# A change to a kernel

A Trainium2 kernel in raw Bass. Each change is traced through the code before it is run; then its result is given, and at the end why.

## The inputs

From the reference program:

~~~python
D_MODEL = 1024
BATCH = 1
SEQ = 1024
DEPTH = 1
MIX_DIM = D_MODEL
RWKV_HEADS = 8
RWKV_HEAD_DIM = 64
RWKV_DIM = RWKV_HEADS * RWKV_HEAD_DIM
LORA_W = 64
LORA_A = 64
LORA_G = 128
DIFF_HEADS = 4
DIFF_HEAD_DIM = 64
DIFF_DIM = DIFF_HEADS * 2 * DIFF_HEAD_DIM
RWKV_COLS = 3 * RWKV_DIM + LORA_W + LORA_A + LORA_G
DIFF_COLS = 3 * DIFF_DIM
IN_COLS = RWKV_COLS + DIFF_COLS
Q_BLOCK = 128
D_FF = 2816
CONV_WIDTH = 3
DECAY_SCALE = math.exp(-0.5)
RWKV_LN_EPS = 64e-5
NORM_EPS = 1e-6
SUBLN_EPS = 1e-5
NEG_INF = -1e30
CHUNK = 64
HEAD_DIM = 64
H_FOX = 8
H_CHK = 8
W_FOX = H_FOX * HEAD_DIM
W_CHK = H_CHK * HEAD_DIM
LEFT_CHUNKS = 8
MAX_REL = 128
N_REL = 2 * MAX_REL + 1
N_BRANCH = 2
D_FF_2 = 4 * D_MODEL
EPS = 1e-6
NEG = -1e30
N_IN = 3 * W_FOX + H_FOX + 3 * W_CHK + N_BRANCH * D_MODEL
SPLITS = tuple(np.cumsum([W_FOX, W_FOX, W_FOX, H_FOX, W_CHK, W_CHK, W_CHK]).tolist())
_drawn_inputs = setup_inputs
def setup_inputs(seed=0):
    out = dict(first_inputs(seed))
    for name, value in second_inputs(seed + 1).items():
        if name != "x":
            out[name + "_2"] = value
    return out
def setup_inputs(seed=0):
    import zlib
    import numpy as np
    out = dict(_drawn_inputs(seed))
    spreads = {}
    factors = {'k_k': 8.0,
     'ln_x_b': 5.452,
     'lambda_q1': 8.0,
     'conv_b': 3.24,
     'norm1_2': 8.0,
     'rel_bias_2': 3.632,
     'norm2_2': 4.076,
     'final_norm_2': 2.673}
    for name, (base, spread) in spreads.items():
        noise = np.random.default_rng([zlib.crc32(name.encode()), seed]).standard_normal(out[name].shape)
        drawn = base * np.exp(spread * noise) if base else spread * noise
        out[name] = __import__('jax').numpy.asarray(drawn.astype(out[name].dtype))
    for name, factor in factors.items():
        out[name] = (out[name] * factor).astype(out[name].dtype)
    return out
~~~

## The kernel

This version passes the check below. Parts that the changes do not touch are left out, as marked.

~~~python
import math
from contextlib import ExitStack
from dataclasses import dataclass
import numpy as np
import concourse.bass as bass
from concourse import mybir
F32 = mybir.dt.float32
F32R = mybir.dt.float32r
ALU = mybir.AluOpType
ACT = mybir.ActivationFunctionType
AX_X = mybir.AxisListType.X
P = 128
T = 1024
D = 1024
KT = D // P
# ... lines 16 to 22 left out
FF_TILES = D_FF // P
# ... lines 24 to 72 left out
TILE_ORDER = [0, 4, 1, 5, 2, 6, 3, 7]
LAST_ORDER = [0, 3, 4, 5, 6, 1, 2, 7]
DOWN_PRODUCTS = ["P2", "P1", "P5", "P6", "P3", "P7", "P4"]
DOWN_BANK = {"P2": 4, "P5": 4, "P3": 4, "P1": 0, "P6": 0, "P7": 0, "P4": 0}
DOWN_OPENS = ("P2", "P1", "P5")
DOWN_TO = {"P2": (0, 0), "P1": (0, 0), "P6": (0, 1), "P5": (1, 1), "P7": (1, 1), "P3": (0, 1), "P4": (1, 0)}
# ... lines 79 to 108 left out
EIGHTH = T // 8
# ... lines 110 to 118 left out
class Steps:
    def __init__(self, sem, names):
        self.sem, self.names, self.at = sem, names, 0
        self.index = {name: k for k, name in enumerate(names)}
        assert len(self.index) == len(names)
    def start(self, eng):
        eng.sem_inc(self.sem, len(self.names))
    def done(self, instruction, name):
        assert self.names[self.at % len(self.names)] == name, (name, self.names[self.at % len(self.names)])
        self.at += 1
        instruction.then_inc(self.sem, 1)
    def wait(self, eng, name, j):
        eng.wait_ge(self.sem, j * len(self.names) + (len(self.names) + self.index[name] + 1))
    def wait_last(self, eng, names, j):
        if names:
            self.wait(eng, max(names, key=self.index.get), j)
    def wait_iterations(self, eng, j):
        eng.wait_ge(self.sem, j * len(self.names) + len(self.names))
def build_program(nc, a, out):
    ctx = ExitStack()
    with ctx:
# ... lines 140 to 143 left out
        def sem(name):
            return ctx.enter_context(nc.semaphore(name))
# ... lines 146 to 159 left out
        small = at("small", 206.75, [P, 64])
# ... lines 161 to 163 left out
        sq = at("sq", 192, [P, 2, T])
# ... lines 165 to 167 left out
        root = at("root", 200, [P, T // 4])
# ... lines 169 to 245 left out
        ps = ctx.enter_context(nc.psum_tensor("ps", [P, 8, HALF], F32))
# ... lines 247 to 355 left out
        x_sq = sem("x_sq")
# ... lines 357 to 359 left out
        ss_done = sem("ss_done")
        stat_root = sem("stat_root")
        spread_set = sem("spread_set")
        spread_done = sem("spread_done")
# ... lines 364 to 385 left out
        def split_hi(act, n, s, first=False):
# ... lines 387 to 389 left out
            nc.scalar.activation(wh[:, s, :, :], wraw[:, s, :, :], ACT.Copy).then_inc(w_hi, 1)
# ... lines 391 to 422 left out
        def square_act(act, q, tile, part=slice(0, T)):
            if q >= 2:
                act.wait_ge(ss_done, q - 1)
            nc.scalar.activation(sq[:, q % 2, part], tile, ACT.Square).then_inc(x_sq, 1)
        def square_halves(act, q, half, waits):
            act.wait_ge(ss_done, q - 1)
            for h, (done, count) in enumerate(waits):
                act.wait_ge(done, count)
                ins = nc.scalar.activation(sq[:, q % 2, h * HALF:(h + 1) * HALF], half(h), ACT.Square)
            ins.then_inc(x_sq, 1)
        STAT_BANK = 4
        HALF_BANK = 5
        FIRST_COLS, SECOND_COLS = slice(0, EIGHTH), slice(EIGHTH, 2 * EIGHTH)
        QUARTERS = [slice(32 * q, 32 * q + 32) for q in range(4)]
        QUARTER_TOKENS = [slice(q * T // 4, (q + 1) * T // 4) for q in range(4)]
        ALL, FIRST, SECOND = slice(0, T), slice(0, HALF), slice(HALF, T)
        def half_sums(of, start, stop, bank, to):
            for j in range(4):
                mm = nc.tensor.matmul(ps[QUARTERS[j], bank, to], ones[:, :], of[:, j * EIGHTH:(j + 1) * EIGHTH],
                                      start=start, stop=stop)
            return mm
        def quarter_sums(of, start, stop):
            for q in range(4):
                mm = nc.tensor.matmul(ps[QUARTERS[q], STAT_BANK, 0:T // 4], ones[:, :], of[:, QUARTER_TOKENS[q]],
                                      start=start, stop=stop)
            return mm
        def square_sum_pe(pe, q):
            if q and q % KT == 0:
                pe.wait_ge(stat_root, q // KT)
            pe.wait_ge(x_sq, q + 1)
            quarter_sums(sq[:, q % 2, :], q % KT == 0, q % KT == KT - 1).then_inc(ss_done, 1)
        def first_half_square_sum_pe(pe, q):
            if q % KT == 0:
                pe.wait_ge(stat_root, q // KT)
            pe.wait_ge(x_sq, q + 1)
            half_sums(sq[:, q % 2, FIRST], q % KT == 0, q % KT == KT - 1, STAT_BANK, FIRST_COLS).then_inc(ss_done, 1)
        def post_sums_pe(pe, q, summed=KT - 1):
            pe.wait_ge(stat_root, q // KT)
            pe.wait_ge(ss_done, q + summed)
            quarter_sums(ss, True, False)
            if summed < KT - 1:
                pe.wait_ge(x_sq, q + KT - 1)
                quarter_sums(sq[:, 0, :], False, False).then_inc(ss_done, 1)
            pe.wait_ge(x_sq, q + KT)
            quarter_sums(sq[:, 1, :], False, True).then_inc(ss_done, 1)
        def first_half_sums_pe(pe, q):
            pe.wait_ge(ss_done, q + KT - 2)
            half_sums(ss[:, FIRST], True, False, HALF_BANK, FIRST_COLS)
            for m in (KT - 2, KT - 1):
                pe.wait_ge(x_sq, q + m + 1)
                half_sums(sq[:, m % 2, FIRST], False, m == KT - 1, HALF_BANK, FIRST_COLS).then_inc(ss_done, 1)
        spread = bank2(3)
        def spread_pe(pe, k):
            pe.wait_ge(rstd_ready, k + 1)
            for w, half in ((spread_even, 0), (spread_odd, 1)):
                for r in range(2):
                    mm = nc.tensor.matmul(ps[:, 6 + r, half * T // 4:(half + 1) * T // 4], w[ROWS[r], :], root[ROWS[r], :],
                                          start=True, stop=True)
            mm.then_inc(spread_done, 1)
        def spread_half_pe(of, half, row):
            rows = ROWS[row]
            for w, j in ((spread_even, 2 * row), (spread_odd, 2 * row + 1)):
                mm = nc.tensor.matmul(ps[:, 6 + half, j * EIGHTH:(j + 1) * EIGHTH], w[rows, :], of[rows, :],
                                      start=True, stop=True)
            return mm
        def rstd_copy_act(act, k):
            act.wait_ge(spread_done, k + 1)
            nc.scalar.activation(rstd[:, :], spread, ACT.Copy).then_inc(rstd_copied, 1)
        def square_sum_dve(dve, q, part=ALL):
            dve.wait_ge(x_sq, q + 1)
            if q % KT == 0:
                if q:
                    dve.wait_ge(stat_root, q // KT)
                nc.vector.tensor_copy(ss[:, part], sq[:, q % 2, part]).then_inc(ss_done, 1)
            else:
                dve.wait_ge(ss_done, q)
                nc.vector.tensor_tensor(ss[:, part], ss[:, part], sq[:, q % 2, part], ALU.add).then_inc(ss_done, 1)
        def prep_act(act, r, q, gain, ready, part=ALL):
            kt, tile = r % KT, src_first[r % 4] if r < KT else src[:, r % 2, part]
            act.wait_ge(ready[0], ready[1])
            nc.scalar.activation(xh[:, kt, part], tile, ACT.Identity, scale=col(gain, kt)).then_inc(x_hi, 1)
# ... lines 504 to 514 left out
        def stat_root_act(act, k, bank=STAT_BANK, part=slice(0, T // 4)):
            act.wait_ge(ss_done, KT * (k + 1))
            nc.scalar.activation(root[:, part], ps[:, bank, part], ACT.Sqrt, bias=small[:, 0:1], scale=1.0 / D)\
                .then_inc(stat_root, 1)
        def stat_reciprocal(dve, k, part=slice(0, T // 4)):
            dve.wait_ge(stat_root, k + 1)
            nc.vector.reciprocal(root[:, part], root[:, part]).then_inc(rstd_ready, 1)
# ... lines 522 to 582 left out
        out_act = Steps(sem("out_act"), ["square", "root", "ln0", "ln1", "hi"])
        out_dve = Steps(sem("out_dve"), ["sum", "mean", "center", "var", "rr", "norm", "gate0", "gate1"])
# ... lines 585 to 938 left out
        def ln_act(act, j):
            for h in range(2):
                out_pe.wait(act, f"tY{h}", j)
                out_act.done(fn_act(y_mix[:, h * HALF:(h + 1) * HALF], ps[:, out_bank(j) + 4 * h, :], ACT.Identity,
                                    bias=col("ln_x_b", j), scale=col("ln_x_w", j)), f"ln{h}")
# ... lines 944 to 1090 left out
        def center_dve(dve, j):
            tt = nc.vector.tensor_tensor
            rw_dve.wait(dve, "Y1", j)
            out_dve.done(nc.vector.tensor_reduce(y_mean[:, :, :], yb[:, :, :, :], AX_X, ALU.add), "sum")
            out_dve.wait(dve, "sum", j)
# ... lines 1096 to 1105 left out
        def scale_dve(dve, j):
            out_act.wait(dve, "root", j)
# ... lines 1108 to 1431 left out
        def d1_program_act(act):
# ... lines 1433 to 1446 left out
            def scale(b, n):
# ... lines 1448 to 1450 left out
            def square(b, n):
                d1_dve.wait(act, f"os{b}{n}", 0)
                if n or b:
                    d1_act.wait(act, f"sq{b}{n - 1}" if n else f"sq{b - 1}{TT - 1}", 0)
                d1_act.done(fn(sq_out[:, :], osb1[b % 2][:, n, :], ACT.Square, accum_out=osq1[b % 2][:, n:n + 1]), f"sq{b}{n}")
            def root(b):
                d1_act.wait(act, f"sq{b}{TT - 1}", 0)
# ... lines 1458 to 1518 left out
        def d1_program_dve(dve):
# ... lines 1520 to 1554 left out
            def normed(b):
                d1_act.wait(dve, f"root{b}", 0)
# ... lines 1557 to 1697 left out
        PAIRS, FOX_PAIRS = 8, 4
# ... lines 1699 to 2008 left out
        def q7_last_low(dve):
            n = unit2(Q2_LAST)
            dve.wait_ge(w_hi, n + 1)
            p7_pe.wait(dve, "P5", F1_PAIRS + Q2_PAIRS - 1)
            nc.vector.tensor_tensor(wl_last[:, :, :], w_last[:, :, :], wh_last[:, :, :].bitcast(F32),
                                    ALU.subtract).then_inc(w_lo, 1)
        def q7_outputs(dve, g, p):
# ... lines 2016 to 2019 left out
            p7_pe.wait(dve, "P2", j)
# ... lines 2021 to 2038 left out
        def round2(act, u):
# ... lines 2040 to 2044 left out
            if of_qk(u):
# ... lines 2046 to 2048 left out
                nc.scalar.activation(hs[:, k, :], st2[:, k, :], ACT.Copy).then_inc(hl_hi, 1)
# ... lines 2050 to 2161 left out
        def a2_bias_loads(sp, b):
            j = b % FOX_PAIRS
            for m in range(2):
                row = (cneg_d[2 * j + m:2 * j + m + 1, :] if b < FOX_PAIRS else rel_d[2 * j + m:2 * j + m + 1])
                if b < FOX_PAIRS:
                    sp.dma_start(bias2[:, m, :], bass.AP(tensor=row.tensor, offset=row.offset, ap=[[0, P], [1, T]]))\
                        .then_inc(a2_bias, 16)
                else:
                    for q in range(0, P, REL_COPIES):
                        sp.dma_start(bias2[q:q + REL_COPIES, m, 0:BAND],
                                     bass.AP(tensor=row.tensor, offset=row.offset + (P - 1 - q),
# ... lines 2173 to 2200 left out
        down_added = sem("down_added")
# ... lines 2202 to 2226 left out
        out_stored = sem("out_stored")
        last_out = sem("last_out")
        rt_added = sem("rt_added")
        token_scaled = sem("token_scaled")
# ... lines 2231 to 2241 stand in the diff
        w7_act = Steps(sem("w7_act"), ["h01", "hA", "hB", "h6"])
        w7_dve = Steps(sem("w7_dve"), ["S1", "S2", "S3", "S4", "l01", "lA", "lB", "l6"])
        w7_loaded = [sem(f"w7_loaded{h}") for h in range(2)]
        t7_act = Steps(sem("t7_act"), ["raw", "h1", "h2", "h3", "h4"])
# ... lines 2246 to 2256 left out
        def post_scale(dve, kt, part=ALL):
            by = spread if part == ALL else ps[:, 6, :]
            nc.vector.tensor_tensor(y[:, kt, part], y[:, kt, part], by, ALU.mult).then_inc(scaled, 1)
        def post_add(dve, k, kt, gain, r0, q0, part=ALL):
# ... lines 2261 to 2263 left out
            dve.wait_ge(x_lo, r0 + kt - 1)
            dve.wait_ge(x_sq, q0 + kt - 1)
            dve.wait_ge(src_stored[s], 16 * ((r0 + 8 * k + kt) // 2))
            nc.vector.scalar_tensor_tensor(out=src[:, s, part], in0=y[:, kt, part], scalar=col(gain, kt),
# ... lines 2268 to 2273 stand in the diff
                if kt + 1 < KT:
                    if k == 0 and kt + 1 == KT - 1:
                        dve.wait_ge(evac_done, U_OUT + KT)
                    post_scale(dve, kt + 1, part)
                else:
                    dve.wait_ge(added, KT * (k + 1))
                    dve.wait_ge(x_hi, r0 + kt)
                    nc.vector.tensor_scalar(xh[:, kt, part], src[:, kt % 2, part], col(pre_gain, kt), None, ALU.mult)\
                        .then_inc(x_hi, 1)
# ... lines 2283 to 2288 stand in the diff
                    prep_act(act, r0 + kt, q0 + kt, pre_gain, (added, KT * k + kt + 1), part)
                else:
                    act.wait_ge(added, KT * (k + 1))
                    square_act(act, q0 + kt, src[:, kt % 2, part], part)
                ins = nc.scalar.activation(y[:, kt, part], src[:, kt % 2, part], ACT.Identity, scale=col(pre_gain, kt))
# ... lines 2294 to 2299 stand in the diff
                    sp.wait_ge(src_stored[s], 16 * 4)
            for kt in range(KT):
                if kt >= 2:
                    sp.wait_ge(added, KT * k + kt - 1)
                elif k:
                    h1_dve.wait(sp, f"r{KT - 2 + kt}", 0)
                sp.dma_start(hres[:, kt % 2, part], residual[kt][:, part]).then_inc(h_loaded[kt % 2], 16)
        def second_half_squares_act(act, m):
            if m < 4:
                act.wait_ge(down_added, down_added_by(down1, "P3", m))
            else:
                act.wait_ge(down_added, down_added_by(down1, "P7", m - 4))
            if m >= 2:
                h1_dve.wait(act, f"a{m - 2}", 0)
            h1_act.done(nc.scalar.activation(sq[:, m % 2, SECOND], y[:, m, SECOND], ACT.Square), f"q{m}")
        def second_half_sum_dve(dve, m):
            h1_act.wait(dve, f"q{m}", 0)
            if m == 0:
                dve.wait_ge(stat_root, 3)
                ins = nc.vector.tensor_copy(ss[:, SECOND], sq[:, 0, SECOND])
            else:
                h1_dve.wait(dve, f"a{m - 1}", 0)
                ins = nc.vector.tensor_tensor(ss[:, SECOND], ss[:, SECOND], sq[:, m % 2, SECOND], ALU.add)
            h1_dve.done(ins, f"a{m}")
        def second_half_sums_pe(pe):
            pe.wait_ge(down_added, down_added_by(down1, "P3"))
            h1_dve.wait(pe, f"a{KT - 1}", 0)
            h1_pe.done(half_sums(ss[:, SECOND], True, True, STAT_BANK, FIRST_COLS), "sum")
        def second_half_root_act(act):
            h1_pe.wait(act, "sum", 0)
            h1_act.done(nc.scalar.activation(root1[:, :], ps[:, STAT_BANK, FIRST_COLS], ACT.Sqrt,
                                             bias=small[:, 0:1], scale=1.0 / D), "root")
        def second_half_reciprocal_dve(dve):
            h1_act.wait(dve, "root", 0)
            h1_dve.done(nc.vector.reciprocal(root1[:, :], root1[:, :]), "rec")
        def second_half_spread_pe(pe):
            h1_dve.wait(pe, "rec", 0)
            h1_pe.done(spread_half_pe(root1, 1, 0), "spread0")
            h1_pe.wait(pe, "spread0", 0)
            h1_pe.done(spread_half_pe(root1, 1, 1), "spread")
        def second_half_loads(sp, kt):
            if kt >= 2:
                h1_dve.wait(sp, f"r{kt - 2}", 0)
# ... lines 2343 to 2345 left out
        def second_half_row_dve(dve, kt):
            s = kt % 2
            if kt == 0:
                h1_pe.wait(dve, "spread", 0)
            h1_dve.done(nc.vector.tensor_tensor(y[:, kt, SECOND], y[:, kt, SECOND], ps[:, 7, :], ALU.mult), f"m{kt}")
            h1_dve.wait(dve, f"m{kt}", 0)
            if kt >= 2:
                h1_dve.wait(dve, f"l{kt - 2}", 0)
                h1_act.wait(dve, f"s{kt - 2}", 0)
            dve.wait_ge(h_loaded[s], 16 * (4 + kt // 2 + 1))
            dve.wait_ge(src_stored[s], 16 * ((16 + kt) // 2))
            h1_dve.done(nc.vector.scalar_tensor_tensor(
                out=src[:, s, SECOND], in0=y[:, kt, SECOND], scalar=col("ln_ffn_post", kt), in1=hres[:, s, SECOND],
                op0=ALU.mult, op1=ALU.add), f"r{kt}")
        def second_half_lo_dve(dve, kt):
            h1_act.wait(dve, f"x{kt}", 0)
            h1_dve.done(nc.vector.scalar_tensor_tensor(
                out=xl[:, kt, SECOND], in0=src[:, kt % 2, SECOND], scalar=col("norm1_2", kt),
                in1=xh[:, kt, SECOND].bitcast(F32), op0=ALU.mult, op1=ALU.subtract), f"l{kt}")
        def second_half_dve(dve, kt):
            second_half_row_dve(dve, kt)
            if kt:
                second_half_lo_dve(dve, kt - 1)
        def second_half_act(act, kt):
            tile = src[:, kt % 2, SECOND]
            h1_dve.wait(act, f"r{kt}", 0)
            h1_act.done(nc.scalar.activation(xh[:, kt, SECOND], tile, ACT.Identity, scale=col("norm1_2", kt)), f"x{kt}")
            nc.scalar.activation(y[:, kt, SECOND], tile, ACT.Identity, scale=col("norm1_2", kt))
            h1_act.done(nc.scalar.activation(sq1[:, kt, FIRST], tile, ACT.Square), f"s{kt}")
            act.dma_start(residual[kt][:, SECOND], tile).then_inc(src_stored[kt % 2], 16)
        def second_half_square_sums(pe, kts):
            for kt in kts:
                h1_act.wait(pe, f"s{kt}", 0)
                mm = half_sums(sq1[:, kt, FIRST], kt == 0, kt == KT - 1, STAT_BANK, SECOND_COLS)
            h1_pe.done(mm, f"p{kts[-1]}")
        def second_half_products(pe, u, bank, after):
            for kt in range(KT):
                h1_dve.wait(pe, f"l{kt}", 0)
                if kt == 0:
                    pe.wait_ge(w_lo, U_FA + u + 1)
                    pe.wait_ge(evac_done, U_FA + u - 1)
                    pe.wait_ge(down_added, down_added_by(down1, "P4", bank))
                half_tile(bank, u, kt, SECOND)
                if kt in after:
                    after[kt](pe)
        def first_half_spread_pe(pe):
            pe.wait_ge(rstd_ready, 4)
# ... lines 2393 to 2405 stand in the diff
                                      start=kt == 0 and k == 0, stop=kt == KT - 1 and k == 2)
            return mm
        def first_half_units(pe):
            for kt in range(KT):
                first_half_square_sum_pe(pe, 32 + kt)
                if kt == 0:
                    for b in (0, 2):
                        pe.wait_ge(down_added, down_added_by(down1, "P4", b))
                pe.wait_ge(x_lo, 16 + kt + 1)
# ... lines 2415 to 2423 stand in the diff
            if name == "P4" and d.last:
                return d.last[c if c < 4 else c - 4]
            return (d.later if d.later and i >= 4 else d.homes)[i % 4]
        def down_kts(d, i):
            return d.kts[d.steps[i][1]]
        def down_weight_loads(d, i):
            return {"P5": 1 if d.tokens else 2, "P6": 1 if d.tokens else 0}.get(d.steps[i][0], 1)
        def down_loaded_by(d, i):
            s = i % 4
            whole = sum(16 * (1 + down_weight_loads(e, j)) for e in downs[:downs.index(d)] for j in range(s, len(e.steps), 4))
            return whole + sum(16 * (1 + down_weight_loads(d, j)) for j in range(s, i + 1, 4))
        def down_done_by(d, i, b=3):
            return 4 * (d.first + i) + b + 1
        def down_added_by(d, name, b=3):
            return 28 * downs.index(d) + 4 * DOWN_PRODUCTS.index(name) + b + 1
        def down_sums_by(d, i):
            return d.sums + sum(name in d.summed for name, _ in d.steps[:i + 1])
        def down_weight(d, k, h, c):
            r = (k * sum(d.kts) + sum(d.kts[:c])) * P
            return d.weights[r:r + d.kts[c] * P, h * HALF:(h + 1) * HALF].rearrange("(k p) n -> p k n", p=P)
        def down_load(sp, d, i):
            name, c = d.steps[i]
            n, home, loaded = d.kts[c], down_home(d, i), g_loaded[i % 4]
            if name == "P4" and d.last:
                if c < 3:
                    sp.wait_ge(loaded, down_loaded_by(d, i - 4))
                    sp.wait_ge(down_done, down_done_by(d, d.steps.index(("P6", len(d.kts) - 1))))
# ... lines 2451 to 2459 left out
            k = sum(d.kts[:c])
# ... lines 2461 to 2464 left out
            elif name != "P6":
                sp.dma_start(home.d_raw[:, 0:n, :], down_weight(d, *d.raw[name], c)).then_inc(loaded, 16)
            if name == ("P6" if d.tokens else "P5"):
                sp.dma_start(d.kept2[c][:, 0:n, :], down_weight(d, 1, 1, c)).then_inc(loaded, 16)
        def down_weight_source(d, i):
# ... lines 2470 to 2472 left out
            return {"P6": d.kept2 if d.tokens else d.kept1, "P5": d.kept1 if d.tokens else d.kept2}[name][c] \
                if name in ("P6", "P5") else down_home(d, i).d_raw
        def down_sums_dve(dve, d, i):
# ... lines 2476 to 2482 left out
            if name == "P5":
# ... lines 2484 to 2488 left out
            elif name == "P6":
                dve.wait_ge(g_sum, down_sums_by(d, d.steps.index(("P5", c))))
# ... lines 2491 to 2500 left out
        def down_hi_act(act, d, i):
            n, home = down_kts(d, i), down_home(d, i)
            act.wait_ge(g_loaded[i % 4], down_loaded_by(d, i))
            g_act.done(nc.scalar.activation(home.f_hi[:, 0:n, :], home.f_raw[:, 0:n, :], ACT.Copy), "f")
            if d.steps[i][0] in d.summed:
                act.wait_ge(g_sum, down_sums_by(d, i))
            g_act.done(nc.scalar.activation(home.d_hi[:, 0:n, :], down_weight_source(d, i)[:, 0:n, :], ACT.Copy), "d")
# ... lines 2508 to 2512 left out
        def down_prepare_dve(dve, d, i):
            down_sums_dve(dve, d, i)
            down_lo_dve(dve, d, i)
# ... lines 2516 to 2534 left out
        def down_products(pe, d, i, between={}):
            name, c = d.steps[i]
            down_ready_pe(pe, d, i)
            for b in range(4):
                if b in between:
                    between[b](pe)
                if c == 0 and name in DOWN_BEFORE:
                    pe.wait_ge(down_added, down_added_by(d, DOWN_BEFORE[name], b))
# ... lines 2543 to 2550 left out
        def down_sum_done(eng, d, name, b):
            last = len(d.steps) - 1
            if name == "P4":
# ... lines 2554 to 2556 left out
        def down_ends(d):
            return {i: name for i, (name, c) in enumerate(d.steps) if c == len(d.kts) - 1 and name != "P4"}
        def feature_add(dve, d, name, b):
# ... lines 2560 to 2568 stand in the diff
                ins = nc.vector.tensor_tensor(part, bank, part, ALU.add)
            ins.then_inc(down_added, 1)
        def token_add(dve, d, name, b):
            row, h = DOWN_TO[name]
            down_sum_done(dve, d, name, b)
            part = yo[:, 4 * row + b, h * HALF:(h + 1) * HALF]
            bank, scale = ps[:, DOWN_BANK[name] + b, :], token_s2[:, 4 * row + b:4 * row + b + 1]
            if name in ("P2", "P6", "P5"):
                ins = nc.vector.tensor_scalar(part, bank, scale, None, ALU.mult)
            else:
                if name == "P4":
                    dve.wait_ge(rt_added, rt_added_by(KT - 1))
                else:
                    dve.wait_ge(down_added, down_added_by(d, {"P1": "P2", "P7": "P5", "P3": "P6"}[name], b))
                ins = nc.vector.scalar_tensor_tensor(out=part, in0=bank, scalar=scale, in1=part, op0=ALU.mult, op1=ALU.add)
            ins.then_inc(down_added, 1)
        def root_table_act(act):
            nc.scalar.activation(small[:, 6:7], small[:, 0:1], ACT.Sqrt, bias=small[:, 0:1], scale=1.0 / D)\
                .then_inc(root_table, 1)
        def first_half_squares_act(act, m):
            q, b = 24 + m, m % 4
            act.wait_ge(ss_done, q - 1)
            if m < 4:
                act.wait_ge(down_added, down_added_by(down1, "P1", b))
                tile = y[:, m, FIRST]
            else:
# ... lines 2595 to 2600 stand in the diff
            t1, t2, t3, t4 = (sums1[:, j, 1, :] for j in range(4))
            tt = nc.vector.tensor_tensor
            ff1_dve.wait(dve, "m", 2 * k + 1)
            if k:
# ... lines 2605 to 2618 left out
        def turn_residual(pe, kt):
            pe.wait_ge(h_loaded[kt % 2], 16 * 20)
            if kt < 2:
                pe.wait_ge(down_added, down_added_by(down2, "P3"))
# ... lines 2623 to 2628 left out
        def add_residual(dve, kt):
            dve.wait_ge(rt_turned, kt + 1)
            dve.wait_ge(down_added, down_added_by(down2, "P3"))
# ... lines 2632 to 2640 left out
        def last_token_add(dve):
            dve.wait_ge(gain_loaded, 16)
            for m in range(TT + 1):
                if 4 <= m < TT:
                    token_add(dve, down2, "P4", m - 4)
                if m:
                    t = m - 1
                    dve.wait_ge(out_stat, 2 * m)
                    nc.vector.reciprocal(token_rstd[:, t:t + 1], token_ss[:, t:t + 1]).then_inc(out_row, 1)
# ... lines 2650 to 2653 left out
        def token_roots_act(act):
            for m in range(TT):
                if m < 4:
                    act.wait_ge(rt_added, rt_added_by(KT - 1))
                else:
                    act.wait_ge(down_added, down_added_by(down2, "P4", m - 4))
# ... lines 2660 to 2662 left out
                nc.scalar.activation(token_ss[:, m:m + 1], token_ss[:, m:m + 1], ACT.Sqrt, bias=small[:, 0:1],
                                     scale=1.0 / D).then_inc(out_stat, 1)
# ... lines 2665 to 2670 left out
        down1 = Down(down_steps(kts1), kts1, 0, 0, False, a["w_down"], act1_d,
                     {"P2": 0, "P3": 1, "P1": 2, "P5": 3, "P6": 4, "P7": 5, "P4": 6},
                     {"P2": (1, 0), "P1": (0, 0), "P5": (0, 1), "P7": (1, 1), "P3": (1, 0), "P4": (1, 1)}, ("P5", "P6", "P7", "P3"),
# ... lines 2674 to 2687 left out
        LAST1, TURNS = (d.steps.index(("P4", 0)) for d in downs)
        def x7_scale(act, k, ready):
            i, odd = k // 2, k % 2
            act.wait_ge(ready[0], ready[1])
            x7_act.done(nc.scalar.activation(x7_raw[i][:, odd:odd + 5:4, :],
                                             src[:, odd, :].rearrange("p (h n) -> p h n", h=2), ACT.Identity,
                                             scale=col("norm2_2", TILE_ORDER[k])), f"a{odd}")
# ... lines 2695 to 2709 left out
        def w7_load(sp, p):
# ... lines 2711 to 2713 left out
            else:
                p7_pe.wait(sp, "P4", PAIR0 + p - 2)
# ... lines 2716 to 2801 left out
        def pair_sums(dve, p, what):
            row, half, bank, part, name, copy, last = {
# ... lines 2804 to 2810 left out
        def pair_squares(dve, p, row):
            if p == 0:
                dve.wait_ge(src_stored[row], 16 * 20)
# ... lines 2814 to 2837 left out
        def token_sums(pe):
            pe.wait_ge(evac_done, U_UP2)
            pe.wait_ge(ss_done, 47)
            pe.wait_ge(x_sq, 48)
# ... lines 2842 to 2846 left out
        def token_scales(dve):
# ... lines 2848 to 2851 left out
            nc.vector.reciprocal(token_s2[:, :], token_s2[:, :]).then_inc(token_scaled, 1)
# ... lines 2853 to 2881 left out
        def r7_load_second(sp, g, p):
            if p == 1:
                sp.wait_ge(w_lo, g.units)
            elif p > 1:
                p7_pe.wait(sp, "P4", g.first + p - 2)
            sp.dma_start(r7_raw2[p % 2][:, :, :, :].rearrange("p a k c -> p (a k) c"),
                         g.weights(p, 1)).then_inc(w7_loaded[p % 2], 16)
        def r7_load_first(sp, g, p):
            if p:
                p7_pe.wait(sp, "P2", g.first + p - 1)
# ... lines 2892 to 2895 left out
        def r7_sums(dve, g, p):
# ... lines 2897 to 2903 left out
            if p:
                p7_pe.wait(dve, "P5", g.first + p - 1)
# ... lines 2906 to 2986 left out
        def r7_outputs(dve, g, p):
# ... lines 2988 to 2991 left out
            p7_pe.wait(dve, "P2", g.first + p)
# ... lines 2993 to 2999 left out
        def r7_scale(dve, g, p, x):
# ... lines 3001 to 3005 left out
            row = "gv".index(x)
# ... lines 3007 to 3017 left out
        def ff1_tap(act, t, x):
# ... lines 3019 to 3024 left out
            ff1_act.done(nc.scalar.activation(cb[:, r, :], ub[:, r, 2:T + 2], ACT.Identity,
                                              scale=col("conv_w", 2 * 2 * FF_TILES + F1_TILE[t] + FF_TILES * r),
                                              bias=col("conv_b", F1_TILE[t] + FF_TILES * r)), f"c{x}")
# ... lines 3028 to 3056 left out
        def _(sp):
# ... lines 3058 to 3132 left out
            p7_pe.wait(sp, "P2", last)
# ... lines 3134 to 3137 left out
            p7_pe.wait(sp, "P5", last)
            down_load(sp, down1, 1)
            down_load(sp, down1, 2)
            p7_pe.wait(sp, "P4", last)
# ... lines 3142 to 3166 left out
            sp.dma_start(small[0:FOX_HEADS, 5:6], a["forget_bias"]).then_inc(fa_loaded, 16)
# ... lines 3168 to 3184 left out
            for p in range(Q2_PAIRS):
# ... lines 3186 to 3188 left out
                else:
                    p7_pe.wait(sp, "P2", last)
# ... lines 3191 to 3214 left out
            p7_pe.wait(sp, "P4", last)
# ... lines 3216 to 3247 left out
            for p in range(PAIRS2):
                if p + 1 < PAIRS2:
                    w7_load(sp, p + 1)
                else:
                    p7_pe.wait(sp, "P4", PAIR0 + p - 1)
# ... lines 3253 to 3256 left out
            p7_pe.wait(sp, "P4", PAIR0 + PAIRS2 - 1)
# ... lines 3258 to 3278 left out
        def _(pool):
# ... lines 3280 to 3283 left out
            nc.gpsimd.memset(small[:, 0:1], NORM_EPS).then_inc(consts, 1)
            pool.wait_ge(consts, 3)
            nc.gpsimd.memset(small[:, 1:2], RWKV_LN_EPS).then_inc(consts, 1)
# ... lines 3287 to 3381 left out
        def _(act):
# ... lines 3383 to 3401 left out
            for u in range(FIRST1):
# ... lines 3403 to 3405 left out
                if u < 8:
                    if u >= 2:
                        act.wait_ge(hi_stored[s], 16 * (u // 2))
                    nc.scalar.activation(hs1[:, s, :], stage1[:, s, :], ACT.Copy).then_inc(hl1_hi, 1)
# ... lines 3410 to 3419 left out
            for kt in range(KT):
# ... lines 3421 to 3423 left out
                if kt < KT - 1:
                    act.wait_ge(mm_done, n + 1)
                    nc.scalar.activation(y[:, kt, :], bank2(n % 2), ACT.Copy).then_inc(evac_done, 1)
# ... lines 3427 to 3430 left out
            stat_root_act(act, 1)
            nc.scalar.activation(y[:, KT - 1, :], bank2((U_UP - 1) % 2), ACT.Copy).then_inc(evac_done, 1)
            split_hi(act, U_UP + 1, 1)
            post_norm_act(act, 0, 8, 16, "ln_ffn_pre")
            stat_root_act(act, 2)
# ... lines 3436 to 3453 left out
            for p in range(F1_PAIRS):
# ... lines 3455 to 3466 left out
                else:
                    down_hi_act(act, down1, 0)
# ... lines 3469 to 3472 left out
                else:
                    down_hi_act(act, down1, 1)
                r7_copies(act, ring1, p, "c21")
            ff1_tap(act, FF_TILES - 1, "g")
            down_hi_act(act, down1, 2)
            ff1_tap(act, FF_TILES - 1, "v")
            ff1_gelu(act, FF_TILES - 1)
            for i in range(3, LAST1 + 3):
                down_hi_act(act, down1, i)
                if i in (12, 13):
                    split_hi(act, U_FA + i - 12, i - 12)
                elif i == LAST1:
                    root_table_act(act)
                    for m in range(4):
                        second_half_squares_act(act, m)
                        first_half_squares_act(act, m)
                elif i == LAST1 + 1:
                    for m in range(4, KT):
# ... lines 3491 to 3503 stand in the diff
            second_half_act(act, 7)
            for m in (6, 7):
# ... lines 3506 to 3512 stand in the diff
            act.wait_ge(fa_dve, 2)
            nc.scalar.activation(fa_abs[:, :], fa[:, :], ACT.Abs).then_inc(fa_act, 1)
            act.wait_ge(fa_act, 1)
            nc.scalar.activation(fa_abs[:, :], fa_abs[:, :], ACT.Exp, scale=-1.0).then_inc(fa_act, 1)
            act.wait_ge(fa_act, 2)
            nc.scalar.activation(fa_abs[:, :], fa_abs[:, :], ACT.Ln, bias=ones[0:FOX_HEADS, 0:1]).then_inc(fa_act, 1)
            act.wait_ge(tri_made, 2)
            nc.scalar.activation(tri_r[:, :], tri[:, :], ACT.Copy).then_inc(a2_consts, 1)
            nc.scalar.activation(ident_r[:, :], ident[:, :], ACT.Copy).then_inc(a2_consts, 1)
# ... lines 3522 to 3532 left out
            for p in range(Q2_PAIRS):
# ... lines 3534 to 3544 left out
                else:
                    n = unit2(Q2_LAST)
                    act.wait_ge(w_loaded[n % 2], 8 * (n - n % 2) + 16)
                    nc.scalar.activation(wh_last[:, :, :], w_last[:, :, :], ACT.Copy).then_inc(w_hi, 1)
# ... lines 3549 to 3560 left out
            for m in range(KT):
# ... lines 3562 to 3567 left out
                nc.scalar.activation(xh2[:, m, :], merged[:, m % 2, :], ACT.Copy).then_inc(m_hi, 1)
# ... lines 3569 to 3740 left out
        def _(dve):
# ... lines 3742 to 3745 left out
            for k, w in enumerate((spread_even, spread_odd)):
                nc.vector.memset(w[:, :], 0.0).then_inc(spread_set, 1)
                dve.wait_ge(spread_set, 3 * k + 1)
                for r in range(2):
                    row = 64 * r + 32 * k
                    nc.vector.memset(w[row:row + 1, :], 1.0).then_inc(spread_set, 1)
# ... lines 3752 to 3762 left out
            nc.vector.tensor_copy(small[:, 2:3], ps[:, 4, 0:1]).then_inc(lam_dve, 1)
            dve.wait_ge(cols_ready, 16)
            for kt in range(KT + 1):
                s = kt % 2
                if kt < KT:
                    dve.wait_ge(xt_done, kt + 1)
                    if kt >= 4:
                        dve.wait_ge(x_lo, kt - 3)
                        dve.wait_ge(x_sq, kt - 3)
# ... lines 3772 to 3795 left out
            stat_reciprocal(dve, 2)
# ... lines 3797 to 3853 left out
            for i in range(3, LAST1 + 2):
                down_prepare_dve(dve, down1, i)
                if i == 5:
                    input_sums1(dve, FF_TILES // 2 - 1)
                if i - 2 in ends:
                    for b in range(4):
                        feature_add(dve, down1, ends[i - 2], b)
                        if ends[i - 2] == "P7" and b:
                            second_half_sum_dve(dve, 3 + b)
                if i == LAST1:
                    for m in range(4):
                        second_half_sum_dve(dve, m)
                        square_sum_dve(dve, 24 + m, FIRST)
            second_half_sum_dve(dve, KT - 1)
# ... lines 3868 to 3892 stand in the diff
            nc.vector.tensor_tensor(fa[:, :], ps[0:FOX_HEADS, 0:2, :].rearrange("p a n -> p (a n)"),
                                    rstd[0:FOX_HEADS, :], ALU.mult).then_inc(evac_done, 1)
            for s in range(2):
                dve.wait_ge(src_stored[s], 16 * 16)
            dve.wait_ge(fa_loaded, 16)
            dve.wait_ge(evac_done, U_FA + 1)
            nc.vector.tensor_scalar(fa[:, :], fa[:, :], small[0:FOX_HEADS, 5:6], None, ALU.add).then_inc(fa_dve, 1)
# ... lines 3900 to 3960 left out
            for k in range(KT):
# ... lines 3962 to 3965 left out
                if k >= 2:
                    dve.wait_ge(x_sq, 40 + k - 1)
# ... lines 3968 to 4048 left out
~~~

## The check

Each version is built for the chip and then run in the instruction-level simulator with its race detector on. The run must end, and the outputs must be finite and agree with the reference within bounds. A version can fail by a data race, a semaphore race, a deadlock, NaN or inf, wrong values, a read of memory that it has not written, or a refusal by the build. The simulator fills memory that was never written with NaN and refuses most reads of bytes that still belong to an earlier tile. The race detector takes semaphore waits and drains, with what follows from them, as order. Queue order serves between TensorE's matmuls and transposes, except in the row-tile case below; on another engine it does not order a compute instruction's write after an earlier compute instruction's read, whatever the distance. It also counts as data races, when nothing orders them, two engines on one PSUM bank and 32-partition quadrant, reads included; two matmuls from different row tiles of one tiling mode into one bank and quadrant; and two Pool instructions in which different Q7 cores both read or both write the same 16 partitions, the cores being counted from each operand's start partition. A wait on an engine's compute instruction covers its earlier compute instructions. Most reads of SBUF or PSUM bytes last written under another tensor's name are refused, padding included.

## Change 1, to the kernel above

~~~diff
--- before.py
+++ after.py
@@ -2231,11 +2231,11 @@
         g_loaded = [sem(f"g_loaded{s}") for s in range(4)]
         act2_stored = [sem(f"act2_stored{s}") for s in range(2)]
         h1_act = Steps(sem("h1_act"), [f"q{m}" for m in range(KT)] + ["root"] +
-                       [f"{x}{kt}" for kt in range(KT) for x in "xs"])
+                       [f"{x}{kt}" for kt in range(KT) for x in "xs"] + ["root2"])
         h1_dve = Steps(sem("h1_dve"), [f"a{m}" for m in range(KT)] + ["rec"] +
                        ["m0", "r0"] + [f"{x}{k}" for kt in range(1, KT) for x, k in (("m", kt), ("r", kt), ("l", kt - 1))] +
-                       [f"l{KT - 1}"])
-        h1_pe = Steps(sem("h1_pe"), ["sum", "spread0", "spread", "p3", "first0", "p7", "both0"])
+                       [f"l{KT - 1}", "rec2"])
+        h1_pe = Steps(sem("h1_pe"), ["sum", "spread0", "spread", "p3", "first0", "p7", "second0", "second1", "last0"])
         s1_dve = Steps(sem("s1_dve"), ["T1", "T3", "T2", "T4"])
         x7_act = Steps(sem("x7_act"), ["a0", "h0", "a1", "h1", "h23", "h456"])
         x7_dve = Steps(sem("x7_dve"), ["T1", "x0", "T2", "T4", "x1", "T3", "x23", "x456"])
@@ -2268,6 +2268,8 @@
                                            in1=hres[:, s, part], op0=ALU.mult, op1=ALU.add).then_inc(added, 1)
         def post_norm(dve, k, post_gain, r0, q0, pre_gain, part=ALL):
             dve.wait_ge(spread_done, 2 * k + 2)
+            if k:
+                dve.wait_ge(down_added, down_added_by(down1, "P4"))
             post_scale(dve, 0, part)
             for kt in range(KT):
                 post_add(dve, k, kt, post_gain, r0, q0, part)
@@ -2283,6 +2285,9 @@
                 if k and kt % 4 == 0:
                     h1_pe.wait(dve, f"p{kt + 3}", 0)
                 prep_dve(dve, r0 + kt, q0 + kt, pre_gain, part=part)
+                if k and kt == 3:
+                    h1_act.wait(dve, "root2", 0)
+                    h1_dve.done(nc.vector.reciprocal(root[:, SECOND_COLS], root[:, SECOND_COLS]), "rec2")
         def post_norm_act(act, k, r0, q0, pre_gain, part=ALL):
             for kt in range(KT):
                 if kt < KT - 1:
@@ -2294,6 +2299,10 @@
                 if kt == KT - 1:
                     t7_act.done(ins, "raw")
                 act.dma_start(residual[kt][:, part], src[:, kt % 2, part]).then_inc(src_stored[kt % 2], 16)
+                if k and kt == 2:
+                    h1_pe.wait(act, "p7", 0)
+                    h1_act.done(nc.scalar.activation(root[:, SECOND_COLS], ps[:, STAT_BANK, SECOND_COLS], ACT.Sqrt,
+                                                     bias=small[:, 0:1], scale=1.0 / D), "root2")
         def post_norm_loads(sp, k, part=ALL):
             if k == 0:
                 for s in range(2):
@@ -2393,13 +2402,18 @@
             h1_pe.done(spread_half_pe(root[:, FIRST_COLS], 0, 0), "first0")
             h1_pe.wait(pe, "first0", 0)
             spread_half_pe(root[:, FIRST_COLS], 0, 1).then_inc(spread_done, 1)
-        def both_halves_spread_pe(pe):
+        def next_second_half_spread_pe(pe, row):
+            if row == 0:
+                h1_dve.wait(pe, "rec2", 0)
+            else:
+                h1_pe.wait(pe, "second0", 0)
+            h1_pe.done(spread_half_pe(root[:, SECOND_COLS], 1, row), f"second{row}")
+        def next_first_half_spread_pe(pe):
             pe.wait_ge(rstd_ready, 5)
-            spread_half_pe(root[:, FIRST_COLS], 0, 0)
-            h1_pe.done(spread_half_pe(root[:, SECOND_COLS], 1, 0), "both0")
-            h1_pe.wait(pe, "both0", 0)
-            spread_half_pe(root[:, FIRST_COLS], 0, 1)
-            spread_half_pe(root[:, SECOND_COLS], 1, 1).then_inc(spread_done, 1)
+            h1_pe.wait(pe, "second1", 0)
+            h1_pe.done(spread_half_pe(root[:, FIRST_COLS], 0, 0), "last0")
+            h1_pe.wait(pe, "last0", 0)
+            spread_half_pe(root[:, FIRST_COLS], 0, 1).then_inc(spread_done, 1)
         def half_tile(bank, u, kt, part):
             for w, x, k in ((wh, xh, 0), (wh, xl, 1), (wl, xh, 2)):
                 mm = nc.tensor.matmul(ps[:, bank, :], w[:, u, kt, :], x[:, kt, part],
@@ -2415,9 +2429,11 @@
                 mm = half_tile(0, 0, kt, FIRST)
                 if 1 <= kt < KT - 1:
                     half_tile(2, 1, kt - 1, FIRST)
+                if kt in (4, 5):
+                    next_second_half_spread_pe(pe, kt - 4)
             mm.then_inc(mm_done, 1)
             half_tile(2, 1, 6, FIRST)
-            both_halves_spread_pe(pe)
+            next_first_half_spread_pe(pe)
             half_tile(2, 1, 7, FIRST).then_inc(mm_done, 1)
         def down_home(d, i):
             name, c = d.steps[i]
@@ -2560,9 +2576,7 @@
             row, h = DOWN_TO[name]
             down_sum_done(dve, d, name, b)
             part, bank = y[:, 4 * row + b, h * HALF:(h + 1) * HALF], ps[:, DOWN_BANK[name] + b, :]
-            if name in ("P2", "P6", "P5", "P4"):
-                if name == "P4":
-                    dve.wait_ge(x_sq, 24 + 4 + b + 1)
+            if name in ("P2", "P6", "P5"):
                 ins = nc.vector.tensor_copy(part, bank)
             else:
                 dve.wait_ge(down_added, down_added_by(d, {"P1": "P2", "P7": "P5", "P3": "P6"}[name], b))
@@ -2595,6 +2609,8 @@
                 down_sum_done(act, down1, "P4", b)
                 tile = ps[:, DOWN_BANK["P4"] + b, :]
             nc.scalar.activation(sq[:, q % 2, FIRST], tile, ACT.Square).then_inc(x_sq, 1)
+            if m >= 4:
+                nc.scalar.activation(y[:, m, FIRST], tile, ACT.Copy).then_inc(down_added, 1)
         def input_sums1(dve, k):
             b21, b22 = fout[:, 0, 0:HALF], fout[:, 0, HALF:T]
             b11, b12 = fout[:, 1, 0:HALF], fout[:, 1, HALF:T]
@@ -3491,13 +3507,13 @@
                         second_half_squares_act(act, m)
             second_half_root_act(act)
             down_hi_act(act, down1, LAST1 + 3)
-            for kt in (0, 1, 2):
+            for kt in (0, 1):
                 second_half_act(act, kt)
             down_hi_act(act, down1, LAST1 + 4)
-            for kt in (3, 4):
+            second_half_act(act, 2)
+            down_hi_act(act, down1, LAST1 + 5)
+            for kt in (3, 4, 5):
                 second_half_act(act, kt)
-            down_hi_act(act, down1, LAST1 + 5)
-            second_half_act(act, 5)
             first_half_squares_act(act, 4)
             second_half_act(act, 6)
             first_half_squares_act(act, 5)
@@ -3506,7 +3522,7 @@
                 first_half_squares_act(act, m)
             stat_root_act(act, 3, HALF_BANK, FIRST_COLS)
             post_norm_act(act, 1, 16, 32, "norm1_2", FIRST)
-            stat_root_act(act, 4)
+            stat_root_act(act, 4, STAT_BANK, FIRST_COLS)
             split_hi(act, U_FA + 2, U_FA % 2)
             rstd_copy_act(act, 4)
             split_hi(act, U_QKV2 + 2, U_QKV2 % 2)
@@ -3868,25 +3884,20 @@
             down_prepare_dve(dve, down1, LAST1 + 2)
             second_half_reciprocal_dve(dve)
             down_prepare_dve(dve, down1, LAST1 + 3)
-            for kt in (0, 1, 2):
+            for kt in (0, 1):
                 second_half_dve(dve, kt)
             down_prepare_dve(dve, down1, LAST1 + 4)
-            for kt in (3, 4):
+            second_half_dve(dve, 2)
+            down_prepare_dve(dve, down1, LAST1 + 5)
+            for kt in (3, 4, 5, 6):
                 second_half_dve(dve, kt)
-            down_prepare_dve(dve, down1, LAST1 + 5)
-            for kt in (5, 6):
-                second_half_dve(dve, kt)
-            feature_add(dve, down1, "P4", 0)
             square_sum_dve(dve, 28, FIRST)
             second_half_dve(dve, 7)
-            feature_add(dve, down1, "P4", 1)
             square_sum_dve(dve, 29, FIRST)
             second_half_lo_dve(dve, 7)
-            for b in (2, 3):
-                feature_add(dve, down1, "P4", b)
             stat_reciprocal(dve, 3, FIRST_COLS)
             post_norm(dve, 1, "ln_ffn_post", 16, 32, "norm1_2", FIRST)
-            stat_reciprocal(dve, 4)
+            stat_reciprocal(dve, 4, FIRST_COLS)
             t7_sum(dve, 1, "T1")
             dve.wait_ge(rstd_copied, 3)
             dve.wait_ge(mm_done, U_FA + 1)
~~~

### Trace

1. The diff, hunk by hunk.
 - `h1_act` gains `root2`, `h1_dve` gains `rec2`, and `h1_pe` replaces `both0` with `second0`, `second1`, `last0`.
 - `post_norm`: for k=1, a wait on `down_added` P4, and a reciprocal of `root[:, SECOND_COLS]` after kt=3.
 - `post_norm_act`: for k=1, after kt=2, a Sqrt from bank 4 columns 128:256 into `root`.
 - The joint spread is split into second-half parts (bank 7) and first-half parts (bank 6). The former are placed in `first_half_units` at kt 4 and 5.
 - `feature_add` loses its P4 case; `first_half_squares_act` copies the P4 banks to `y` and increments `down_added`.
 - The last down preparations and second-half rows are reordered on ACT and DVE.
 - `stat_root_act(4)` and `stat_reciprocal(4)` are narrowed to FIRST_COLS.

2. Step names. `done` asserts list order. ACT finishes x7, s7 in `second_half_act(act, 7)` before `post_norm_act`, so `root2` last is right. DVE finishes l7 before `post_norm`, so `rec2` last is right. On PE, `second0` and `second1` come at kt 4 and 5 and `last0` after the loop. The unprinted part must issue `p7` before `first_half_units`: the whole loop of that function is printed and holds no `p7`, and `first0`, `p7` come earlier in the list. The names agree.

3. Does moving the P4 increments to ACT make `down_added` ambiguous? `down_added_by(down1, "P4", b)` is 24+b+1 = 25..28. DVE gives the first 24. ACT increments after `down_sum_done(act, down1, "P4", b)`, that is, after P4's last chunk. P4 reuses banks 0..3, the same as P7, and `c == 0` waits on the entry of `DOWN_BEFORE` for each b; that table is left out, but bank reuse fits P7, counts 21..24. All four banks pass c=0 before the last chunk, so 24 is reached before ACT adds one. ACT then adds in b order. No ambiguity is visible.

4. Is the new copy legal and complete? P4 has `DOWN_TO` (1,0): `y[:, 4+b, 0:512]`. ACT writes `y[:, m, FIRST]` for m=4+b from the same fp32 bank, legal for ScalarE. The Square and Copy read one bank on one engine, and the later increment covers the Square. PE waits for 25 and 27 before overwriting banks 0 and 2. DVE reads `y[:, 4.., FIRST]` only after the new wait for 28. The removed `x_sq` wait protected a DVE read of that bank which no longer exists. This closes.

5. Can the reorder deadlock? DVE rows 0,1 need ACT s, x of earlier rows only. `down_hi_act(LAST1+4)` follows `second_half_act(1)`, which needs r1, issued before DVE's preparation of LAST1+4. `second_half_act(2)` needs r2, issued by DVE before preparation LAST1+5. Rows 3..6: r5 needs s3; r6 needs s4 and l4, which need ACT kt=4. `first_half_squares_act(4)` waits `ss_done` 27, from the sums of 24..26. `second_half_act(6)` needs r6, issued before DVE's sum 28. No cycle shows.

6. The spreads. `second0` waits `rec2`; DVE issues it after prep kt=3, and PE reaches it after kt=4's `x_lo` wait. `second1` waits `second0`, which separates the two row tiles. Bank 7's earlier DVE readers m0..m7 precede `rec2` on DVE. `last0` waits `rstd_ready` 5, after every DVE read of bank 6 in `post_norm`, and its second row waits for it. These close.

7. Is the `root2` read of PSUM bank 4 ordered against PE? The new read is `ps[:, STAT_BANK, SECOND_COLS]`, bank 4, columns 128:256, all 128 partitions. Its only new wait is `h1_pe.wait(act, "p7", 0)`. That orders the data being read. But PE then runs `first_half_square_sum_pe(pe, 32 + kt)`, which is `half_sums(..., STAT_BANK, FIRST_COLS)`: bank 4, columns 0:128, all four quadrants.
 - kt=0: q=32 needs `stat_root` 4 and `x_sq` 33. Its start flag clears written-bits but leaves the data in columns 128:256, so values survive.
 - kt=1: q=33 needs `x_sq` 34.
 - kt=2: q=34 needs `x_sq` 35.
 - kt=3: q=35 needs `x_sq` 36.

8. Which of these are ordered with `root2`? By its printed form, `square_act` for q=34 waits `ss_done` ≥ 33, so the sum of q=32 is complete. The sum of q=33 gives `ss_done` 34 and the sum of q=34 gives 35; neither is required before `root2`. The q=34 square increments `x_sq` to 35 in ACT's kt=2 part, ahead of `root2` on the queue. That releases PE's q=34 sum, while ACT goes on to the `y` activation, the DMA and then the Sqrt. PE's waits before that sum are `x_sq` 35 and the earlier `x_lo` 18; none names `root2`. The tail of `prep_act` is left out, but nothing there could make the sum 34 follow `root2`, and a completion wait for `ss_done` 35 does not appear between.

9. Could another chain close it? DVE waits for `root2` only after kt=3's preparation, so `rec2` orders PE from kt=4's spread onward, which protects sums 37 and later. It does nothing for q=33 and q=34. Disjoint columns do not help: the Trainium skill on PSUM says two engines in one bank and quadrant collide even at different addresses, reads included. The old code read both column ranges in one `stat_root_act(4)`, after `ss_done` 40, with no sums still running.

10. The narrowed `stat_root_act(4)` still waits `ss_done` 40, and the reciprocal matches its columns. `root` SECOND_COLS is written by ACT, then inverted by DVE after `root2`. Values would be the same as before.

11. Weighing. Most moves are well guarded: the `down_added` transfer, the spread row tiles and the Steps order. The fault is the ACT read of bank 4 beside PE's sums of q=33 and q=34 in the same bank and quadrants, with no semaphore either way. It depends on no rare schedule for a detector that goes by waits. The forecast is a data race through a PSUM bank conflict.

Verdict before the run: it fails with a data race (chance of passing: 6 in 100).

### Result

The version failed with a data race.

~~~text
PsumBankConflict: PSUM bank conflict (core 0): Activation READ(ps) and the earlier PE WRITE(ps) both use PSUM bank 4, partitions 0-31, and nothing orders them: the earlier instruction is PE instruction #8901 and engine Activation is only synchronized with PE instructions through #8897.
Prior Instruction I-16236 :  PE Matmult wait:S[x_sq]>=34 out=[dt.float32@ps_set+2048:[[4096, 32], [1, 128]]] in=[dt.float32@sq_66_set+1024:[[2048, 128], [1, 128]], dt.float32@ones_59_set:[[32, 128], [1, 32]]] start_tensor_calc=False stop_tensor_calc=False tile_size=(128, 32) tile_position=(0, 0) 
Current Instruction I-4488 : ACT Activation wait:S[h1_pe]>=15 out=[dt.float32@root_70_set+128:[[256, 128], [1, 128]]] in=[dt.float32@ps_set+2176:[[4096, 128], [1, 128]], dt.float32@small_61_set:[[64, 128], [1, 1]], 0.0009765625, 0] func=ActivationFunctionType.Sqrt  update:S[h1_act]++1
~~~

## Trying a fix

Steps 7 to 9 found this fault. Activation's Sqrt, waiting for `h1_pe` 15 (`p7`), reads `ps+2176`, bank 4, while the earlier PE Matmult of q=33 (`x_sq` 34, #8901) writes it; order reaches only #8897. `root2` must precede the square that releases sum 32.

~~~diff
--- before.py
+++ after.py
@@ -2290,4 +2290,8 @@
                     h1_dve.done(nc.vector.reciprocal(root[:, SECOND_COLS], root[:, SECOND_COLS]), "rec2")
         def post_norm_act(act, k, r0, q0, pre_gain, part=ALL):
+            if k:
+                h1_pe.wait(act, "p7", 0)
+                h1_act.done(nc.scalar.activation(root[:, SECOND_COLS], ps[:, STAT_BANK, SECOND_COLS], ACT.Sqrt,
+                                                 bias=small[:, 0:1], scale=1.0 / D), "root2")
             for kt in range(KT):
                 if kt < KT - 1:
@@ -2300,8 +2304,4 @@
                     t7_act.done(ins, "raw")
                 act.dma_start(residual[kt][:, part], src[:, kt % 2, part]).then_inc(src_stored[kt % 2], 16)
-                if k and kt == 2:
-                    h1_pe.wait(act, "p7", 0)
-                    h1_act.done(nc.scalar.activation(root[:, SECOND_COLS], ps[:, STAT_BANK, SECOND_COLS], ACT.Sqrt,
-                                                     bias=small[:, 0:1], scale=1.0 / D), "root2")
         def post_norm_loads(sp, k, part=ALL):
             if k == 0:
~~~

With `root2` ahead of the loop, PE's sum 32 waits for `x_sq` 33, which Activation gives later in its order, so sums 32 to 39 all follow the read, and `p7` puts the read after the earlier sums. `root2` stays last in `h1_act`. The new risk is a deadlock if left-out PE work before `p7` needs the first row of `post_norm_act`; that is unlikely, since `first_half_units` comes later. A fault hidden behind the first also remains possible. Chance of passing: 86 in 100.

The patched version passed the check.

The run confirms that the moved read has no conflict left and that waiting for `p7` before row 0 does not deadlock; a chip did not run it. The patch cures the fault: `root2` now precedes the square that releases sum 32. That the square comes from `prep_act` rests on its left-out tail. Given up is that Activation can do rows 0 and 1 before `p7`: row 0 now waits for it. Sum 32 was already ordered before `root2` at the old place. The "must" in the try is too strict: a wait for `ss_done` 35 just before the Sqrt at the old place would put sums 32 to 34 before the read, and sums 35 to 39 wait for squares that Activation gives after it. That version was not run. No other printed place needs the mend.

## Why change 1 failed

The rule that decides is bank by quadrant, reads included; the check and the Trainium skill's page on PSUM both state it, so disjoint columns do not help. Before the change one `stat_root_act(act, 4)` read both column ranges after `ss_done` 40, behind all eight sums. A chip would be at risk too (not run): that page reports `PSUM_COLLISION` and wrong data in colliding reads when the two accesses overlap.

The trace in hindsight. The forecast was right. Step 8 decided it: `square_act` orders only the q=32 sum before `root2`. Step 9 supplied the bank and quadrant rule.

The q=34 pair that the trace also named is unordered by the same lines, but the message does not name it. In the patched version both sums come after the read.

Step 2 rested on the unprinted placement of `p7`, step 3 on the left-out `DOWN_BEFORE`, and step 8 on the left-out tail of `prep_act`. The run of the patched version settles in the simulator the doubts about step order, the `down_added` transfer and deadlock, for the hunks taken together.

To carry over. When a read of PSUM by another engine is moved, list the matmuls into the same bank and quadrant, whatever their columns, and find what puts each one before or after the read. A wait for the data being read does not by itself order the matmuls that come later.
